# Merge the two half-width output buffers into one full-width buffer with a single store semaphore

A Trainium2 kernel in Tile, reviewed for correctness before it was run.

## The reference

~~~python
import numpy as np
def setup_inputs():
    batch, seq, dim = 32, 256, 1024
    return {
        "x": np.random.randn(batch, seq, dim).astype(np.float32),
        "y": np.random.randn(batch, seq, dim).astype(np.float32),
    }
def reference(x: np.ndarray, y: np.ndarray) -> np.ndarray:
    batch, seq, dim = x.shape
    result = np.zeros((batch, seq, dim * 2), dtype=np.float32)
    result[..., 0::2] = x
    result[..., 1::2] = y
    return result.astype(np.float32)
import numpy as _np_drawn
_drawn = setup_inputs
def setup_inputs():
    _np_drawn.random.seed(255864058)
    return _drawn()
~~~

## The kernel before

This version passed the check below.

~~~python
import concourse.bass as bass
import concourse.tile as tile
from concourse import mybir
def _interleave(nc, x, y, out):
    P = 128
    W = 8192
    H = W // 2
    total = 1
    for s in x.shape:
        total *= s
    n = total // (P * W)
    assert n * P * W == total
    def rows(ap, names, k):
        flat = ap.rearrange("b s d -> (b s d)")
        return flat[k * names : (k + 1) * names].rearrange("(p w) -> p w", p=P)
    fp32 = mybir.dt.float32
    xt = [nc.alloc_sbuf_tensor(f"xt{b}", [P, W], fp32).ap() for b in (0, 1)]
    yt = [nc.alloc_sbuf_tensor(f"yt{b}", [P, W], fp32).ap() for b in (0, 1)]
    ot = [nc.alloc_sbuf_tensor(f"ot{b}", [P, W], fp32).ap() for b in (0, 1)]
    xsem = [nc.alloc_semaphore(f"xsem{b}") for b in (0, 1)]
    hsem = nc.alloc_semaphore("hsem")
    ysem = [nc.alloc_semaphore(f"ysem{b}") for b in (0, 1)]
    woven = nc.alloc_semaphore("woven")
    osem = [nc.alloc_semaphore(f"osem{b}") for b in (0, 1)]
    xs = [rows(x, P * W, k) for k in range(n)]
    ys = [rows(y, P * W, k) for k in range(n)]
    os_ = [rows(out, 2 * P * W, k) for k in range(n)]
    nc.sync.dma_start(out=xt[0][:, :H], in_=xs[0][:, :H]).then_inc(xsem[0], 16)
    nc.sync.dma_start(out=xt[0][:, H:], in_=xs[0][:, H:]).then_inc(hsem, 16)
    for k in range(n):
        b = k % 2
        if k >= 2:
            nc.sync.wait_ge(woven, 4 * (k - 2) + 3)
        if k:
            nc.sync.dma_start(out=xt[b], in_=xs[k]).then_inc(xsem[b], 16)
        if k >= 2:
            nc.sync.wait_ge(woven, 4 * (k - 2) + 4)
        nc.sync.dma_start(out=yt[b], in_=ys[k]).then_inc(ysem[b], 16)
    for k in range(n):
        b = k % 2
        for h in (0, 1):
            c = slice(h * H, (h + 1) * H)
            if h == 0:
                nc.vector.wait_ge(xsem[b], 16 * (k // 2 + 1))
            elif k == 0:
                nc.vector.wait_ge(hsem, 16)
            if k:
                nc.vector.wait_ge(osem[h], 16 * k)
            nc.vector.tensor_copy(out=ot[h][:, 0::2], in_=xt[b][:, c]).then_inc(woven, 1)
            if h == 0:
                nc.vector.wait_ge(ysem[b], 16 * (k // 2 + 1))
            nc.vector.tensor_copy(out=ot[h][:, 1::2], in_=yt[b][:, c]).then_inc(woven, 1)
    for k in range(n):
        for h in (0, 1):
            nc.scalar.wait_ge(woven, 4 * k + 2 * h + 2)
            nc.scalar.dma_start(
                out=os_[k][:, h * W : (h + 1) * W], in_=ot[h]
            ).then_inc(osem[h], 16)
    nc.scalar.wait_ge(osem[0], 16 * n)
    used = sorted(s.num for s in [*xsem, hsem, *ysem, woven, osem[0]])
    assert used == list(range(used[0], used[-1] + 1)), used
    nc.scalar.sem_clear(range(used[0], used[-1] + 1))
    nc.sync.nop(nofuse=True).wait_op(osem[1], 16 * n, "sem-ge").then_inc(
        osem[1], -16 * n
    )
def tile_interleave_kernel(tc, x, y, out):
    nc = tc.nc
    tc.close()
    tc.compile()
    _interleave(nc, x, y, out)
    blocks = nc.main_func.blocks
    for engine in (mybir.EngineType.SP, mybir.EngineType.SP):
        opening = blocks[0].instructions
        at, moved = next(
            (b, i)
            for b in blocks[1:]
            for i in b.instructions
            if i.engine == engine and i.opcode == "DMACopy"
        )
        assert not (moved.sync_info and moved.sync_info.on_wait)
        body = at.instructions
        body.remove(moved)
        gate = next(
            n
            for n, i in enumerate(opening)
            if i.engine == engine and i.opcode == "Drain"
        )
        opening.insert(gate, moved)
        at.instructions = body
        blocks[0].instructions = opening
_INS = ['x', 'y']
_OUTS = [((32, 256, 2048), 'float32')]
def kernel(**inputs):
    import numpy as _np
    import concourse.bacc as _bacc
    import concourse.tile as _tile
    from concourse import mybir as _mybir
    from concourse.bass_utils import run_bass_kernel_spmd as _run
    nc = _bacc.Bacc("TRN2", target_bir_lowering=False, num_devices=1)
    arrays, args = {}, []
    for name in _INS:
        a = _np.ascontiguousarray(inputs[name])
        if a.dtype.kind in "iu":
            a = a.astype(_np.int64)
        arrays[f"in_{name}_dram"] = a
        args.append(nc.dram_tensor(f"in_{name}_dram", a.shape, _mybir.dt.from_np(a.dtype), kind="ExternalInput").ap())
    for i, (shape, dtype) in enumerate(_OUTS):
        dt = _mybir.dt.from_np(_np.dtype(dtype))
        args.append(nc.dram_tensor(f"out_{i}_dram", shape, dt, kind="ExternalOutput").ap())
    with _tile.TileContext(nc) as tc:
        tile_interleave_kernel(tc, *args)
    r = _run(nc, [arrays], core_ids=[0])
    got = tuple(r.results[0][f"out_{i}_dram"] for i in range(len(_OUTS)))
    return got[0]
~~~

## The change

The kernel interleaves `x` and `y` element by element, streaming eight 128 x 8192 slabs through SBUF. The change replaces the two half-width output tiles with one `[P, 2 * W]` tile, so each slab needs two full-width strided copies and one 8 MiB store instead of four copies and two stores. The two store semaphores become a single `osem`. The Scalar queue clears the load and copy semaphores at the end, and a `nop` on the Sync queue waits for the last store and returns `osem` to zero.

~~~diff
--- before.py
+++ after.py
@@ -15,55 +15,47 @@
         return flat[k * names : (k + 1) * names].rearrange("(p w) -> p w", p=P)
     fp32 = mybir.dt.float32
     xt = [nc.alloc_sbuf_tensor(f"xt{b}", [P, W], fp32).ap() for b in (0, 1)]
     yt = [nc.alloc_sbuf_tensor(f"yt{b}", [P, W], fp32).ap() for b in (0, 1)]
-    ot = [nc.alloc_sbuf_tensor(f"ot{b}", [P, W], fp32).ap() for b in (0, 1)]
+    ot = nc.alloc_sbuf_tensor("ot", [P, 2 * W], fp32).ap()
     xsem = [nc.alloc_semaphore(f"xsem{b}") for b in (0, 1)]
     hsem = nc.alloc_semaphore("hsem")
     ysem = [nc.alloc_semaphore(f"ysem{b}") for b in (0, 1)]
     woven = nc.alloc_semaphore("woven")
-    osem = [nc.alloc_semaphore(f"osem{b}") for b in (0, 1)]
+    osem = nc.alloc_semaphore("osem")
     xs = [rows(x, P * W, k) for k in range(n)]
     ys = [rows(y, P * W, k) for k in range(n)]
     os_ = [rows(out, 2 * P * W, k) for k in range(n)]
     nc.sync.dma_start(out=xt[0][:, :H], in_=xs[0][:, :H]).then_inc(xsem[0], 16)
     nc.sync.dma_start(out=xt[0][:, H:], in_=xs[0][:, H:]).then_inc(hsem, 16)
     for k in range(n):
         b = k % 2
         if k >= 2:
-            nc.sync.wait_ge(woven, 4 * (k - 2) + 3)
+            nc.sync.wait_ge(woven, 2 * (k - 2) + 1)
         if k:
             nc.sync.dma_start(out=xt[b], in_=xs[k]).then_inc(xsem[b], 16)
         if k >= 2:
-            nc.sync.wait_ge(woven, 4 * (k - 2) + 4)
+            nc.sync.wait_ge(woven, 2 * (k - 2) + 2)
         nc.sync.dma_start(out=yt[b], in_=ys[k]).then_inc(ysem[b], 16)
     for k in range(n):
         b = k % 2
-        for h in (0, 1):
-            c = slice(h * H, (h + 1) * H)
-            if h == 0:
-                nc.vector.wait_ge(xsem[b], 16 * (k // 2 + 1))
-            elif k == 0:
-                nc.vector.wait_ge(hsem, 16)
-            if k:
-                nc.vector.wait_ge(osem[h], 16 * k)
-            nc.vector.tensor_copy(out=ot[h][:, 0::2], in_=xt[b][:, c]).then_inc(woven, 1)
-            if h == 0:
-                nc.vector.wait_ge(ysem[b], 16 * (k // 2 + 1))
-            nc.vector.tensor_copy(out=ot[h][:, 1::2], in_=yt[b][:, c]).then_inc(woven, 1)
+        nc.vector.wait_ge(xsem[b], 16 * (k // 2 + 1))
+        if k == 0:
+            nc.vector.wait_ge(hsem, 16)
+        else:
+            nc.vector.wait_ge(osem, 16 * k)
+        nc.vector.tensor_copy(out=ot[:, 0::2], in_=xt[b]).then_inc(woven, 1)
+        nc.vector.wait_ge(ysem[b], 16 * (k // 2 + 1))
+        nc.vector.tensor_copy(out=ot[:, 1::2], in_=yt[b]).then_inc(woven, 1)
     for k in range(n):
-        for h in (0, 1):
-            nc.scalar.wait_ge(woven, 4 * k + 2 * h + 2)
-            nc.scalar.dma_start(
-                out=os_[k][:, h * W : (h + 1) * W], in_=ot[h]
-            ).then_inc(osem[h], 16)
-    nc.scalar.wait_ge(osem[0], 16 * n)
-    used = sorted(s.num for s in [*xsem, hsem, *ysem, woven, osem[0]])
+        nc.scalar.wait_ge(woven, 2 * k + 2)
+        nc.scalar.dma_start(out=os_[k], in_=ot).then_inc(osem, 16)
+    nc.scalar.wait_ge(woven, 2 * n)
+    nc.scalar.wait_ge(osem, 16 * (n - 1))
+    used = sorted(s.num for s in [*xsem, hsem, *ysem, woven])
     assert used == list(range(used[0], used[-1] + 1)), used
     nc.scalar.sem_clear(range(used[0], used[-1] + 1))
-    nc.sync.nop(nofuse=True).wait_op(osem[1], 16 * n, "sem-ge").then_inc(
-        osem[1], -16 * n
-    )
+    nc.sync.nop(nofuse=True).wait_op(osem, 16 * n, "sem-ge").then_inc(osem, -16 * n)
 def tile_interleave_kernel(tc, x, y, out):
     nc = tc.nc
     tc.close()
     tc.compile()
~~~

## The check

The check is the build for the chip, then a run in the instruction-level simulator with its race detector on. The run must end, and the outputs must be finite and agree with the reference within bounds. The ways it can end:

A. it passes
B. a data race: two accesses to the same memory (SBUF, PSUM or DRAM) that nothing orders
C. a semaphore race: a wait that different increments can meet, or an increment or clear that is not ordered with a wait and can change what the wait sees
D. deadlock or hang: instructions wait on each other for ever, whether the build finds the cycle, the simulator stops, or the run times out
E. NaN or inf turns up in an output or on the way
F. wrong values: finite, but they differ from the reference by more than the check allows
G. a read of memory that was never written or still holds another tile's data, or an access out of bounds
H. the build refuses the kernel: no space, an operand or instruction that the hardware rules do not allow, or a check of the builder such as low-precision accumulation
I. the chip stops the program with an error

## The review, before the run

Sizes: `total` is 8,388,608 and `P * W` is 1,048,576, so n = 8.

**SBUF.** Two `xt` and two `yt` tiles take 32 KiB per partition each, and `ot` takes 64 KiB. The total is 192 KiB, the same as before, so it fits.

**Layout.** Row p of slab k holds 8192 consecutive inputs, and row p of `os_[k]` holds 16384 consecutive outputs. `ot[:, 0::2]` and `ot[:, 1::2]` have 8192 elements each, matching `xt[b]` and `yt[b]`. Both copies together fill `ot` before any store. The dtype is fp32 throughout and values are only copied.

**xt and yt.**
- The k = 0 copy reads both halves of `xt[0]`, after `wait_ge(xsem[b], 16)` and `wait_ge(hsem, 16)`.
- A reload at k >= 2 waits for `woven` at `2 * (k - 2) + 1` for x and `+ 2` for y. Those are exactly the counts after the x copy and the y copy of slab k-2.
- Each of `xsem[b]` and `ysem[b]` has one load in flight at a time. The next increment is issued only after the copy that followed the previous wait.

**ot.**
- The store of slab k waits for `woven` >= 2k + 2, which means both copies are done.
- The copy of slab k+1 waits for `osem` >= 16(k+1), which means that store has landed.
- Stores never overlap, so no `osem` threshold can be met by a mixture of two stores.
- The two copies of a slab write disjoint elements on one in-order engine, as before.

**Block surgery.** The first two SP `DMACopy` instructions are still the two wait-free halves of `xt[0]`. Both moves and the `on_wait` assertion hold.

**sem_clear.** The range covers `xsem`, `hsem`, `ysem` and `woven`, six consecutive allocations. Scalar has seen `woven` >= 16, so Vector has passed every wait. Sync has also passed its `woven` waits (the last is 12), because the slab-7 y load was issued after them and Vector consumed that load. The clear is ordered.

**osem at the end: least trust.** Three engines now use this semaphore.
- Vector waits for up to 112 on it. That wait precedes the last copy, the last store, and therefore the count 128, so it is ordered before any reset.
- Sync resets it: `nc.sync.nop(nofuse=True).wait_op(osem, 16 * n, "sem-ge").then_inc(osem, -16 * n)` takes it from 128 to 0 once the last store lands.
- Scalar issues the last store and afterwards executes `nc.scalar.wait_ge(osem, 16 * (n - 1))`, a wait for 112.

The `nop` depends on the last store completing, and so on Scalar having issued it. It does not depend on Scalar having passed the wait that follows the issue. Nothing after that wait is observed by Sync.

One permitted order is therefore: Scalar issues store 7, osem reaches 128, Sync subtracts 128, and Scalar then tests 0 >= 112 and waits for ever. In the likely timing the wait passes at once, because osem was already 112 before slab 7 was copied and the 8 MiB store takes many microseconds. A real hang is improbable, but a detector that works from ordering should report the decrement against the wait.

The old code avoided this. Scalar waited on and cleared `osem[0]`, while the `nop` on Sync reset `osem[1]`, which Scalar never waited on. The new Scalar wait is also redundant, since `woven` >= 16 already implies osem >= 112. Lowering the threshold from 16n to 16(n-1) does not order it before the reset.

The remaining doubt is whether the detector treats a negative increment as a reset that must follow every earlier wait.

**DMA shape.** Each store row is exactly 64 KiB, double the old row. It is contiguous on both sides, with few descriptors per engine, so refusal is unlikely.

Chances: A 29%, B 3%, C 61%, D 3%, E 0%, F 1%, G 1%, H 2%, I 0%.

Forecast: C

## The result

The version failed with a semaphore race.

~~~text
SemaphoreRace: SP (I-171) decrements semaphore 106:osem from 128 to 0 and is not ordered after Activation (I-170)'s wait for it >= 112, which this update can make false again: on hardware the wait may pass before that, after it, or never.
~~~

## The repair

A later version passed the same check. Against the failing version:

~~~diff
--- before.py
+++ after.py
@@ -21,7 +21,7 @@
     hsem = nc.alloc_semaphore("hsem")
     ysem = [nc.alloc_semaphore(f"ysem{b}") for b in (0, 1)]
     woven = nc.alloc_semaphore("woven")
-    osem = nc.alloc_semaphore("osem")
+    osem = [nc.alloc_semaphore(f"osem{b}") for b in (0, 1)]
     xs = [rows(x, P * W, k) for k in range(n)]
     ys = [rows(y, P * W, k) for k in range(n)]
     os_ = [rows(out, 2 * P * W, k) for k in range(n)]
@@ -42,19 +42,19 @@
         if k == 0:
             nc.vector.wait_ge(hsem, 16)
         else:
-            nc.vector.wait_ge(osem, 16 * k)
+            nc.vector.wait_ge(osem[1 - b], 16 * ((k - 1) // 2 + 1))
         nc.vector.tensor_copy(out=ot[:, 0::2], in_=xt[b]).then_inc(woven, 1)
         nc.vector.wait_ge(ysem[b], 16 * (k // 2 + 1))
         nc.vector.tensor_copy(out=ot[:, 1::2], in_=yt[b]).then_inc(woven, 1)
     for k in range(n):
         nc.scalar.wait_ge(woven, 2 * k + 2)
-        nc.scalar.dma_start(out=os_[k], in_=ot).then_inc(osem, 16)
-    nc.scalar.wait_ge(woven, 2 * n)
-    nc.scalar.wait_ge(osem, 16 * (n - 1))
-    used = sorted(s.num for s in [*xsem, hsem, *ysem, woven])
+        nc.scalar.dma_start(out=os_[k], in_=ot).then_inc(osem[k % 2], 16)
+    assert n % 2 == 0
+    nc.scalar.wait_ge(osem[0], 8 * n)
+    used = sorted(s.num for s in [*xsem, hsem, *ysem, woven, osem[0]])
     assert used == list(range(used[0], used[-1] + 1)), used
     nc.scalar.sem_clear(range(used[0], used[-1] + 1))
-    nc.sync.nop(nofuse=True).wait_op(osem, 16 * n, "sem-ge").then_inc(osem, -16 * n)
+    nc.sync.nop(nofuse=True).wait_op(osem[1], 8 * n, "sem-ge").then_inc(osem[1], -8 * n)
 def tile_interleave_kernel(tc, x, y, out):
     nc = tc.nc
     tc.close()
~~~

## Why

**The fault.** Two lines at the end of `_interleave` act on the same semaphore from different engines:

- Scalar: `nc.scalar.wait_ge(osem, 16 * (n - 1))`
- Sync: `nc.sync.nop(nofuse=True).wait_op(osem, 16 * n, "sem-ge").then_inc(osem, -16 * n)`

With n = 8, Scalar waits for 112 and the `nop` waits for 128, then subtracts 128. These are the numbers in the message: "decrements semaphore 106:osem from 128 to 0" and "Activation (I-170)'s wait for it >= 112".

**How the message comes about.** Each of the eight stores adds 16. Vector's last wait on `osem`, at k = 7, requires it to be at 112 before slab 7 is woven. Scalar then passes its wait for `woven` >= 16 and issues the last store. Its wait for 112 comes after that issue.

Once the store is issued, `osem` can reach 128 without any further step by Scalar. The `nop` needs only that count. Nothing that Scalar does after passing its wait is observed by Sync, so this order is permitted:

1. Scalar issues the last store.
2. The store completes and `osem` reads 128.
3. The `nop` takes it to 0.
4. Scalar tests 0 >= 112.

No increment of `osem` remains after step 3, so Scalar's wait can never be met in that order. The lower threshold does not help, because what is missing is an edge from Scalar's wait to the decrement.

Vector's waits on `osem` are not at fault. The wait for 112 at k = 7 precedes the last copies, which precede the last store, which precedes 128. The version before the change had the same shape on `osem[1]`, with Vector waiting and Sync decrementing, and it passed.

**What the repair does.** Stores alternate between two semaphores through `.then_inc(osem[k % 2], 16)`, so each ends at 64.

- Of the two, Scalar now waits only on `osem[0]`, with `nc.scalar.wait_ge(osem[0], 8 * n)`, and clears it itself through `used`. Wait and clear are in order on one engine.
- The `nop` decrements only `osem[1]`, on which Scalar no longer waits. Vector's waits on `osem[1]` are for 16, 32 and 48, at k = 2, 4 and 6. All precede the slab 7 store that brings the count to 64.
- Vector's last wait on `osem[0]`, for 64 at k = 7, precedes the `woven` count of 16 that Scalar has seen before it clears.

This is a cure: no wait is left that the decrement can overtake. Vector's `wait_ge(osem[1 - b], 16 * ((k - 1) // 2 + 1))` and `assert n % 2 == 0` are there to make the split counts right. Removing `nc.scalar.wait_ge(woven, 2 * n)` has no bearing, because the last trip of the store loop already waits for `woven` >= 16.

**A smaller change, not run.** Deleting only the Scalar wait on `osem` should also remove the race. That wait protects nothing: `osem` is not among the semaphores Scalar clears, and `woven` >= 16 already implies that the first seven stores have landed.

**Not settled.** No output values of the failing version are shown. The merged buffer and its full-width copies and stores are unchanged in the repair, which passed, so they are not in question.

## On a chip

It could hang a chip: the Trainium skill's page "Trainium Architecture — The Big Picture" says that the engines run their own streams in parallel and synchronize only through semaphores, so a Scalar wait that is tested after the decrement finds 0 and nothing raises `osem` again. By the code this is unlikely in practice, since `osem` already stands at 112 when Scalar reaches the wait and an 8 MiB store must finish before the decrement. No chip run is shown.

## The review in hindsight

The review was right on both letter and mechanism. The deciding step was asking what the `nop` depends on: "It does not depend on Scalar having passed the wait that follows the issue." It separated likely timing from guaranteed order, and it did not let the likely timing excuse the missing edge.

It also checked Vector's wait for 112 on the same semaphore and correctly cleared it, so it named the one wait that the tool names. The comparison with the old code, where Scalar never waited on the semaphore that Sync reset, is the split that the repair restores.

It kept 29% on a pass because it was unsure whether the detector treats a negative increment as a reset that must follow earlier waits. The tool's message settles that it does. No real flaw shows in the argument.

## What to carry to other kernels

When several semaphores are merged into one, list every wait on the merged semaphore, engine by engine, and show for each that it has been passed before any clear or decrement can run. A decrement that waits only for a DMA's completion is ordered by it after the waits its issuer passed before the issue, not after the waits the issuer reaches later. A wait that is already satisfied still needs that ordering: lowering its threshold does not supply it. If the wait is moved to a semaphore that its own engine clears afterwards, the other engines' waits on that semaphore still have to be shown to come before the clear.
